# A change to a kernel

A Trainium2 kernel in Tile. Each change is traced through the code before it is run; then its result is given, and at the end why.

## The inputs

From the reference program:

~~~python
D_MODEL = 1024
BATCH = 1
SEQ = 512
DEPTH = 2
N_A_LAYERS = DEPTH // 2
N_B_LAYERS = DEPTH - N_A_LAYERS
CHUNK = 128
GMLP_WIDTH = 2 * D_MODEL
GMLP_GROUPS = 16
GMLP_GROUP_DIM = GMLP_WIDTH // GMLP_GROUPS
N_HEADS = 16
HEAD_DIM = D_MODEL // N_HEADS
Q_BLOCK = 128
FFN_HIDDEN = -(-8 * D_MODEL // (3 * 256)) * 256
EPS = 1e-6
DEPTH_2 = 1
D_PLE = 256
M_HEADS = 4
M_QK = 128
M_V = 256
M_WIDTH = M_HEADS * M_V
M_CHUNK = 64
CONV_W = 4
A_HEADS = 8
A_DH = 64
A_WIDTH = A_HEADS * A_DH
IDX_HEADS = 8
IDX_DH = 64
TOPK_MAX = 256
REL_BUCKETS = 32
REL_MAX_DIST = 128
D_MIX = M_WIDTH + A_WIDTH
PROJ_SIZES = [
    M_HEADS * M_QK,
    M_HEADS * M_QK,
    M_WIDTH,
    M_WIDTH,
    M_WIDTH,
    2 * M_HEADS,
    A_WIDTH,
    A_WIDTH,
    A_WIDTH,
    A_WIDTH,
    IDX_HEADS * IDX_DH,
    IDX_DH,
    IDX_HEADS,
]
PROJ_TOTAL = int(sum(PROJ_SIZES))
SPLIT_POINTS = [int(v) for v in np.cumsum(PROJ_SIZES)[:-1]]
_drawn_inputs = setup_inputs
def setup_inputs(seed=0):
    out = dict(first_inputs(seed))
    for name, value in second_inputs(seed + 1).items():
        if name != "x":
            out[name + "_2"] = value
    return out
def setup_inputs(seed=0):
    import zlib
    import numpy as np
    out = dict(_drawn_inputs(seed))
    spreads = {}
    factors = {'pre_mix_g': 2.991,
     'post_ffn_g': 2.735,
     'a_b_in': 8.0,
     'a_ln_g': 8.0,
     'a_ln_b': 48.082,
     'kv_ada_b': 7.92,
     'kv_norm_g': 3.852,
     'k_norm_g': 8.0,
     'b_q_norm_g': 6.575,
     'rel_bias_2': 3.218,
     'm_norm_2': 3.551}
    for name, (base, spread) in spreads.items():
        noise = np.random.default_rng([zlib.crc32(name.encode()), seed]).standard_normal(out[name].shape)
        drawn = base * np.exp(spread * noise) if base else spread * noise
        out[name] = __import__('jax').numpy.asarray(drawn.astype(out[name].dtype))
    for name, factor in factors.items():
        out[name] = (out[name] * factor).astype(out[name].dtype)
    return out
~~~

## The kernel

This version passes the check below. Parts that the changes do not touch are left out, as marked.

~~~python
from contextlib import ExitStack
import math
import numpy as np
import concourse.bass as bass
from concourse import mybir
F32 = mybir.dt.float32
F32R = mybir.dt.float32r
BF16 = mybir.dt.bfloat16
AF = mybir.ActivationFunctionType
ALU = mybir.AluOpType
AX = mybir.AxisListType
P = 128
# ... lines 13 to 15 left out
KD = 8
GW = 2048
FH = 2816
KF = 22
EPS = 1e-6
RAW = 4
# ... lines 22 to 26 left out
NKB = 8
# ... lines 28 to 31 left out
GU = (0, 3)
DT = (4, 4)
# ... lines 34 to 55 left out
def _vecs(parts):
    out, at = [], 0
# ... lines 58 to 62 left out
def _bucket(dist):
    me = 16
# ... lines 65 to 78 left out
        for at, v in pairs:
# ... lines 80 to 151 left out
def body(tc, nc, a):
    V, S_, G, PE = nc.vector, nc.scalar, nc.gpsimd, nc.tensor
    with ExitStack() as es:
        pc = es.enter_context(tc.tile_pool(name="c", bufs=1))
        pw = es.enter_context(tc.tile_pool(name="w", bufs=4))
        ph = es.enter_context(tc.tile_pool(name="h", bufs=16))
        pt_ = es.enter_context(tc.tile_pool(name="t", bufs=TB))
        psm = es.enter_context(tc.tile_pool(name="sm", bufs=8))
        ps = es.enter_context(tc.tile_pool(name="ps", bufs=4, space=bass.MemoryType.PSUM))
        dr = es.enter_context(tc.tile_pool(name="dr", bufs=1, space=bass.MemoryType.DRAM))
# ... lines 162 to 167 left out
        def tile_of(pool, tag, dt=F32, n=512, bufs=None, p=P):
            kw = {} if bufs is None else {"bufs": bufs}
            return pool.tile([p, n], dt, tag=tag, name=nm(tag), **kw)[:]
        def T(dt=F32):
            return tile_of(pt_, "t", dt)
        def H(dt=F32R):
            return tile_of(ph, "h", dt)
        def small():
            return tile_of(psm, "sm", n=32)
        def junk():
            return tile_of(pc, "junk", BF16)
        def acc():
            return tile_of(ps, "acc")
        def tp():
            return tile_of(ps, "tp")
# ... lines 183 to 187 left out
        def row(src):
            t = tile_of(prow[0], "row", bufs=nrow[0])
            nc.sync.dma_start(t, src.broadcast_to((P, 512)))
            return t
        def scratch(shape, dt=F32):
            return dr.tile(shape, dt, name=nm("scr"))
# ... lines 194 to 201 left out
        modc = pc.tile([P, 112], F32, name="modc")
        gcol = pc.tile([P, 8 * 12], F32, name="gcol")
        kgain = pc.tile([P, 1], F32, name="kgain")
        cact = []
# ... lines 206 to 208 left out
        def load_w(src, n=1024):
            raw = tile_of(pw, "raw", n=1024, bufs=RAW)
            nc.sync.dma_start(raw[:, 0:n], src)
            return raw
        def wsplit(src, n=1024, share=0, alloc=None, raw=None):
            if raw is None:
                raw = load_w(src, n)
            hi, lo = [alloc(F32R) if alloc else tile_of(pw, q, F32R, 1024) for q in ("whi", "wlo")]
            S_.activation(hi[:, 0:n], raw[:, 0:n], AF.Copy)
            lo_n[0] += 1
            e = G if share and lo_n[0] % share == 0 else V
            e.tensor_sub(lo[:, 0:n], raw[:, 0:n], hi[:, 0:n].bitcast(F32))
            return hi, lo
        ADA = []
        for l in range(2):
            for v in ((2, 4, 3, 5) if l == 0 else (1, 0, 2, 4, 3, 5)):
                ADA += [(l * 48 + v * 8 + j) for j in range(8)]
            if l == 0:
# ... lines 227 to 248 stand in the diff
                    if len(done) % 8 == 0:
                        V.tensor_add(modc[:, col - 7:col + 1], modc[:, col - 7:col + 1], vc("adab", col - 7, 8))
                ada_next[0] += 1
        def need(c0):
            while c0 + 7 not in done:
                fill()
            return modc[:, c0:c0 + 8]
        gnext = [0]
        def newg():
            g = gcol[:, gnext[0] * 8:gnext[0] * 8 + 8]
            gnext[0] += 1
            return g
        def gain(csc, gname):
            sc = need(csc)
            g = newg()
            V.scalar_tensor_tensor(g, sc, 1.0, vc(gname, 0, 8), ALU.add, ALU.mult)
            return g
        def gb_row(cg, gname):
            gm = need(cg)
            g = newg()
            V.tensor_mul(g, gm, vc(gname, 0, 8))
            pt = tp()
            PE.transpose(pt[0:8, 0:P], g, ident[:])
            r = T()[0:8, 0:P]
            S_.activation(r, pt[0:8, 0:P], AF.Copy)
            scr = scratch([8, P])
            nc.sync.dma_start(scr[:], r)
            t = tile_of(pc, "gb", n=D)
            nc.sync.dma_start(t, scr[:].rearrange("j p -> (j p)").unsqueeze(0).broadcast_to((P, D)))
            return t
        def rsq(out, ss, scale):
            S_.activation(out, ss, AF.Sqrt, bias=epsc[0:out.partition_size(), :], scale=scale)
            V.reciprocal(out, out)
        def norm_rows(xr, out):
            ss = small()
            for h in range(2):
                S_.activation(junk(), xr[h], AF.Square, accum_out=ss[:, h:h + 1])
# ... lines 286 to 289 left out
        def to_T(ts, xn, g, sh, hi, lo, js=range(KD), spill=None):
# ... lines 291 to 293 left out
            for q, j in enumerate(js):
# ... lines 295 to 297 left out
                src = pt[:, (q % per) * n:(q % per + 1) * n]
                for i, t in enumerate(ts):
                    PE.transpose(src[:, i * P:(i + 1) * P], xn[t][j // 4][:, (j % 4) * P:(j % 4 + 1) * P], ident[:])
                if g is None:
                    S_.activation(hi[j][:, c], src, AF.Copy)
                    V.tensor_sub(lo[j][:, c], src, hi[j][:, c].bitcast(F32))
                    continue
                if spill is not None and q % per == per - 1:
                    raw, f = T(), T()
                    part = [(j - per + 1 + i, slice(i * n, (i + 1) * n)) for i in range(per)]
                    for i, s in part:
                        S_.activation(f[:, s], pt[:, s], AF.Identity, scale=g[:, i:i + 1], bias=sh[:, i:i + 1])
                    V.tensor_copy(raw, pt)
                    nc.gpsimd.dma_start(spill[j - per + 1:j + 1, :, c].rearrange("j p n -> p j n"), b3(raw, per))
                    for i, s in part:
                        V.tensor_copy(hi[i][:, c], f[:, s])
                        V.tensor_sub(lo[i][:, c], f[:, s], hi[i][:, c].bitcast(F32))
                if spill is not None:
                    continue
                if f is None:
                    f = T()
                fj = f[:, (q % per) * n:(q % per + 1) * n]
                if sh is None:
                    S_.activation(fj, src, AF.Copy, scale=g[:, j:j + 1])
                else:
                    S_.activation(fj, src, AF.Identity, scale=g[:, j:j + 1], bias=sh[:, j:j + 1])
                V.tensor_copy(hi[j][:, c], fj)
                V.tensor_sub(lo[j][:, c], fj, hi[j][:, c].bitcast(F32))
        def hpair():
            return [H() for _ in range(KD)], [H() for _ in range(KD)]
# ... lines 328 to 331 left out
        def gemm_a(h, w, n, evac, m=P, group=0, nfill=0, share=0):
            hi, lo = h
            i = 0
            while i < n:
                run = list(range(i, min(n, i + (group if i == 0 and group else 1))))
                ws, accs = [], []
                if len(run) == 1:
                    ws.append(wsplit(w[i], KD * m, share))
                    accs.append(tp() if group and i == group else acc())
                    fill(nfill if i >= 10 or not group else 0)
                    for k in range(KD):
                        mm3(accs[0][0:m], ws[0][0][:, k * m:(k + 1) * m], ws[0][1][:, k * m:(k + 1) * m],
                            hi[k], lo[k], k == 0, k == KD - 1)
                else:
                    raws = []
                    for q in run:
                        accs.append(acc())
                        raws.append(load_w(w[q], KD * m))
                        ws.append([tile_of(pw, q_, F32R, 1024) for q_ in ("whi", "wlo")])
                        S_.activation(ws[-1][0], raws[-1], AF.Copy)
                    for nh, c in enumerate((slice(0, 256), slice(256, 512))):
                        for k in range(KD):
                            for (wh, _), pt in zip(ws, accs):
                                PE.matmul(pt[:, c], wh[:, k * P:(k + 1) * P], hi[k][:, c], start=nh == k == 0, stop=False)
                                PE.matmul(pt[:, c], wh[:, k * P:(k + 1) * P], lo[k][:, c], start=False, stop=False)
                        for (wh, wl), pt, raw in zip(ws, accs, raws):
                            if nh == 0:
                                V.tensor_sub(wl, raw, wh.bitcast(F32))
                            for k in range(KD):
                                PE.matmul(pt[:, c], wl[:, k * P:(k + 1) * P], hi[k][:, c], start=False,
                                          stop=nh == 1 and k == KD - 1)
# ... lines 363 to 369 stand in the diff
            for gi in groups:
                tm = nch if head and gi == groups[0] else tail if gi == groups[-1] else 0
                accs = [acc() for _ in range(NT)]
                def part(t, c, wh, wl):
                    for kk in range(2):
                        k = 2 * c + kk
                        mm3(accs[t], hi[k][:, t * P:(t + 1) * P], lo[k][:, t * P:(t + 1) * P],
# ... lines 377 to 390 stand in the diff
                for t in range(NT):
                    for c, wh, wl in ws:
                        part(t, c, wh, wl)
                    evac(gi, t, accs[t])
        def chunks_a(h, w, n, evac):
            hi, lo = h
            def chunk(q):
                st = []
                def step(ws, k):
                    if k == 0:
                        st.append(acc())
                    c = slice(k * P, (k + 1) * P)
                    mm3(st[0], ws[0][:, c], ws[1][:, c], hi[k], lo[k], k == 0, k == KD - 1)
                    if k == KD - 1:
                        evac(q, st[0])
                return w[q], KD, step
            return [chunk(q) for q in range(n)]
        def chunks_b(h, w, g, kt, evac):
            hi, lo = h
            accs = []
            def chunk(c):
                def step(ws, n):
                    t, kk = n // 2, n % 2
                    k = 2 * c + kk
                    if k == 0:
                        accs.append(acc())
                    r = slice(t * P, (t + 1) * P)
                    o = slice(kk * 512, (kk + 1) * 512)
                    mm3(accs[t], hi[k][:, r], lo[k][:, r], ws[0][:, o], ws[1][:, o], k == 0, k == kt - 1)
                    if k == kt - 1:
                        evac(g, t, accs[t])
                return w[g, c], 2 * NT, step
            return [chunk(c) for c in range(kt // 2)]
        def between(chunks, share=1):
            todo = [(i, ch[2], n) for i, ch in enumerate(chunks) for n in range(ch[1])]
            ws = {}
            owed = [0.0]
            def go(n=None):
                owed[0] = len(todo) if n is None else owed[0] + n
                while owed[0] >= 1 and todo:
                    owed[0] -= 1
                    i, step, k = todo.pop(0)
                    for j in (i, i + 1):
                        if j < len(chunks) and j not in ws:
                            ws[j] = wsplit(chunks[j][0], share=share)
                    step(ws[i], k)
            return go
        def split(f, alloc=None, scale=1.0, out=None):
            h, l = out or [(alloc or H)(F32R) for _ in range(2)]
            S_.activation(h, f, AF.Copy, scale=scale)
            if scale == 1.0:
                V.tensor_sub(l, f, h.bitcast(F32))
            else:
                V.scalar_tensor_tensor(l, f, scale, h.bitcast(F32), ALU.mult, ALU.subtract)
            return h, l
        def post(gb, xsrc, xdst, alloc, done):
            ss = small()
            yg = {}
            def evac(g, t, pt):
                yg[t, g] = T()
                S_.activation(junk(), pt, AF.Square, accum_out=ss[:, 2 * t + g:2 * t + g + 1])
                V.tensor_mul(yg[t, g], pt, gb[:, g * 512:(g + 1) * 512])
                if g == 1:
                    rows = slice(t * P, (t + 1) * P)
                    xr = [alloc(), alloc()]
                    for h in range(2):
                        nc.sync.dma_start(xr[h], xsrc[rows, h * 512:(h + 1) * 512])
                    r = ss[:, 8 + t:9 + t]
                    V.tensor_add(r, ss[:, 2 * t:2 * t + 1], ss[:, 2 * t + 1:2 * t + 2])
                    rsq(r, r, 1.0 / D)
                    for h in range(2):
                        V.scalar_tensor_tensor(xr[h], yg[t, h], r, xr[h], ALU.mult, ALU.add)
                        nc.gpsimd.dma_start(xdst[rows, h * 512:(h + 1) * 512], xr[h])
                    xn = [yg[t, 0], yg[t, 1]]
                    norm_rows(xr, xn)
                    done(t, xn)
            return evac
        def halves(h, mod, spill=None):
            xn, gs = {}, []
            def done(t, n):
                if not gs:
                    gs.extend(mod())
                xn[t] = n
                if t % 2:
                    to_T((t - 1, t), xn, *gs, *h, spill=spill)
            return done
        def ffn(l, h, xsrc, xdst, gb, nxt):
            with tc.tile_pool(name=f"f{l}", bufs=44) as pf:
                def F(dt=F32):
                    return tile_of(pf, "s", dt)
                hh, hl = [], []
                pend = {}
                def evac(i, pt):
                    if i % 2 == 0:
                        pend[0] = T()
                        S_.activation(pend[0], pt, AF.Silu)
                    else:
                        s = pend[0]
                        V.tensor_mul(s, s, pt)
# ... lines 490 to 498 stand in the diff
        plscr = scratch([NT, 2, P, 512])
        accs = [acc() for _ in range(NT)]
        h = hpair()
        with tc.tile_pool(name="l0", bufs=20) as p0:
            prow[0] = p0
            def L(dt=F32):
                return tile_of(p0, "s", dt)
            def L2(dt=F32):
                return tile_of(p0, "d", dt, D, bufs=11)
            EVA = (0, 0)
# ... lines 509 to 514 left out
            for k in range(2):
                wpl.append(load_w(a["w_pl"][k, 0]))
# ... lines 517 to 528 left out
            bscr = scratch([8, 640])
            ada0, raws = {}, {}
            for k in range(PRE):
                ada0[k] = [ada_load(col, L2()) for col in (8 + k, k)]
                if k < 4:
                    raws[k] = load_w(a["w_v"][0, k // 2] if k % 2 == 0 else a["w_u"][k // 2])
# ... lines 535 to 537 left out
            ss = small()
            def embed(t, g):
# ... lines 540 to 543 left out
                ple[t, g] = T()
# ... lines 545 to 548 left out
            def norm2(t):
# ... lines 550 to 552 left out
                for i in range(4):
# ... lines 554 to 557 left out
                    else:
                        S_.activation(c, c, AF.Copy, scale=ri)
            def squares(t):
                for q in range(2):
                    S_.activation(junk(), xn[t][q], AF.Square, accum_out=ss[:, 2 * t + q:2 * t + q + 1])
# ... lines 563 to 572 left out
                cact.append(tile_of(pca, "cact", n=D))
# ... lines 574 to 655 left out
            def ev_u0(i, pt, alloc):
                us[i] = alloc()
                S_.activation(us[i], pt, AF.Gelu_apprx_tanh, bias=vc("bu", i))
# ... lines 659 to 662 left out
            gemm_b(h, a["w_v"], range(1, 4), KD, ev_v, nfill=2, raws=early_w)
            mv = small()
            for t in range(NT):
                V.bn_aggr(mv[:, 2 * t:2 * t + 2], stats[:, t, :, :])
            S_.activation(mv[:, 8:12], mv[:, 1:8:2], AF.Sqrt, bias=epsc[:], scale=1.0)
            V.reciprocal(mv[:, 8:12], mv[:, 8:12])
            def layer_norm(g):
                gr, br = row(a["lng"][g]), row(a["lnb"][g])
                for t in range(NT):
                    v = vt[t, g]
                    V.scalar_tensor_tensor(v, v, mv[:, 2 * t:2 * t + 1], gr, ALU.subtract, ALU.mult)
                    V.scalar_tensor_tensor(v, v, mv[:, 8 + t:9 + t], br, ALU.mult, ALU.add)
            tril = p0.tile([P, P], F32, tag="tril", name="tril", bufs=1)
# ... lines 676 to 678 left out
            def ready(g):
                rows[g] = L()
                nc.sync.dma_start(rows[g], a["wsT"][g])
                V.tensor_mul(b3(rows[g], 4), b3(rows[g], 4), tril[:].unsqueeze(1).broadcast_to((P, 4, P)))
                layer_norm(g)
            def ev_u(i, pt):
# ... lines 685 to 690 left out
                if i not in us:
                    ev_u0(i, pt, T)
# ... lines 693 to 697 left out
                y = T()
                V.tensor_add(b3(y, NT), b3(sp, NT), rows["bs"][:, o].unsqueeze(1).broadcast_to((P, NT, P)))
# ... lines 700 to 703 left out
                yh.append(both[0])
                yl.append(both[1])
            def ev_u1(i, pt):
                for j in range(NU) if i == LATE else ():
                    ev_u(j, None)
                if i < LATE:
                    ev_u0(i + NU, pt, T)
                    late.append(i + NU)
# ... lines 712 to 714 left out
                    late.clear()
                    ev_u(i + NU, pt)
            late = []
            gemm_a(h, a["w_u"][NU:], 16 - NU, ev_u1, share=0)
            gb = gb_row(16, "qmg0")
            hf = hpair()
            gemm_b((yh, yl), a["w_ao"], range(2), 16,
                   post(gb, xs[0], xs[1], L, halves(hf, lambda: (gain(32, "pfg0"), need(24)))), tail=4,
                   nfill=1.5)
        xkeep = {}
        hk = []
        xT = scratch([KD, P, 512])
        def nxt0():
            hk.extend(hpair())
            return halves(hk, lambda: (gain(104, "kvg"), need(96)), xT)
        ffn(0, hf, xs[1], xs[2], lambda: gb_row(40, "qfg0"), nxt0)
        early.close()
        cmask = const("cmask", [P, P], "mask")
        def headnorm(out, alloc):
            st = {}
            def evac(g, t, pt):
                if t == 0:
                    st[g] = (tile_of(pc, "hn", n=64, bufs=2), {}, tile_of(pc, "gb", n=D))
                ss, raw, sq = st[g]
                sq = sq[:, (t % 2) * 512:(t % 2 + 1) * 512]
                S_.activation(sq, pt, AF.Square)
                raw[t] = alloc(g, t)
                V.reduce_sum(ss[:, t * 8:t * 8 + 8], b3(sq, 8), AX.X)
                S_.activation(raw[t], pt, AF.Copy)
                if t == NT - 1:
                    rsq(ss[:, 32:64], ss[:, 0:32], 1.0 / 64)
                    for q in range(NT):
                        r = ss[:, 32 + q * 8:40 + q * 8]
                        V.tensor_mul(b3(raw[q], 8), b3(raw[q], 8), r.unsqueeze(2).broadcast_to((P, 8, 64)))
                        out[q, g] = raw[q]
            return evac
        def vsplit(g, t, pt, alloc, done):
            for q in range(2):
                o = alloc(g * 2 + q, t)
                ov = o.rearrange("p (a b d) -> p a b d", a=2, b=4)
                src = pt[:, q * 256:(q + 1) * 256].rearrange("p (a b d) -> p a b d", a=2, b=2)
                S_.activation(ov[:, :, 0:4:3, :], src, AF.Copy)
                V.tensor_sub(ov[:, :, 1, :], src[:, :, 0, :], ov[:, :, 0, :].bitcast(F32))
                V.tensor_sub(ov[:, :, 2, :], src[:, :, 1, :], ov[:, :, 3, :].bitcast(F32))
                done(g * 2 + q, t, o)
        def logsig(out, xin, n, tmpa):
            V.scalar_tensor_tensor(tmpa, xin, -1.0, xin, ALU.mult, ALU.max)
            S_.activation(tmpa, tmpa, AF.Exp, scale=-1.0)
            S_.activation(tmpa, tmpa, AF.Ln, bias=onec[0:n, :], scale=1.0)
# ... lines 764 to 767 left out
        VL = 3
        FL1 = (10, 0, 2, 3, 2)
        FL2 = (1, 4, 3, 2, 1)
        FL3 = (0, 4, 1, 3, 4)
        def pt_tiles(pool, bufs=1):
            return [pool.tile([P, 1280], F32R, tag=f"pt{q}", name=nm("pt"), bufs=bufs)[:] for q in range(2)]
        TOP, BOT = slice(0, 64), slice(64, 128)
        def stack(src, alloc):
            s0, s1 = alloc(F32R), alloc(F32R)
            for a_, me, ot in ((s0, TOP, BOT), (s1, BOT, TOP)):
# ... lines 778 to 797 stand in the diff
            for t in range(NT):
                PE.transpose(pt[:, t * P:(t + 1) * P], d[t, pr // 4][:, c:c + P], ident[:])
            return pt
        def ptiles(palloc, hd):
            p1, p2, p3 = (palloc(hd) for _ in range(3))
            return [p2[:, 384:512], p1[:, 0:256], p2[:, 0:384], p3]
        def attention(heads, prep, vd, md, palloc, ptalloc, out, go, FILL, done=None):
            qk = {}
            def scores(hd):
                pr, hv = hd // 2, hd % 2
                qs_, kh, kl = qk[pr][hv]
                st, st01 = small(), None
                bias, ptile = ahead.pop(hd)
                ptile = ptile or ptiles(palloc, hd)
                for i in SO:
# ... lines 813 to 824 left out
                    for q, (c0, c1, m) in enumerate(bias(i, p)):
# ... lines 826 to 828 left out
                    S_.activation(p, p, AF.Exp, scale=-1.0, bias=last, accum_out=st[:, 8 + i:9 + i])
                return ptile, st
            def normalise(ptile, st):
                for i in range(NT):
                    V.reciprocal(st[:, 12 + i:13 + i], st[:, 8 + i:9 + i])
                    if i in NA:
                        S_.activation(ptile[i], ptile[i], AF.Copy, scale=st[:, 12 + i:13 + i])
# ... lines 836 to 851 left out
            def values(hd, pts, o):
                hv, hq = hd % 2, hd % 4
                me = slice(64 * hv, 64 * hv + 64)
                ot = slice(64 - 64 * hv, 128 - 64 * hv)
                po = tp()
                for q, pt in enumerate(pts):
# ... lines 858 to 861 left out
                tmp = T()
                S_.activation(tmp[me], po[ot], AF.Copy)
                V.tensor_add(o[me], po[me], tmp[me])
            heads = list(heads)
# ... lines 866 to 872 left out
            for n, hd in enumerate(heads):
# ... lines 874 to 884 left out
                    normalise(*pend)
                go(FILL[3])
                if hd % 2 == 0:
                    o = out(hd // 2)
                values(hd, pts, o)
                if hd % 2 and done:
                    done(hd // 2)
                go(FILL[4])
            go()
        with tc.tile_pool(name="x", bufs=1) as px:
# ... lines 895 to 901 stand in the diff
                for pr in range(4 * g, 4 * g + 4):
                    pt = pair_t(kt_, pr)
# ... lines 904 to 911 stand in the diff
                if q < 2:
                    vt_[t, q] = o
                else:
                    nc.gpsimd.dma_start(vscr[(q - 2) * NT + t], o.bitcast(F32))
            gemm_b(hk, a["w_k"], range(2), KD, headnorm(kt_, ka), head=True, hshare=KH, then={1: lambda: kdone(0)})
            dcol = []
            dscr = scratch([16, 512])
            def forget():
                raw = load_w(a["w_f"], KD * 16)[:, 0:KD * 16]
                w3 = tile_of(pw, "whi", F32R, 1024)[:, 0:KD * 48]
                wv, rv = (q.rearrange("p (k n) -> p k n", k=KD) for q in (w3, raw))
# ... lines 923 to 926 left out
                for k in range(KD):
                    for q in range(2):
                        PE.matmul(pt[0:48], w3[:, k * 48:(k + 1) * 48], hk[q][k], start=k == q == 0,
                                  stop=k == KD - 1 and q == 1)
                f, f2, f3, dd, on = (tile_of(px, "q", bufs=8) for _ in range(5))
                G.memset(on[0:16], 1.0)
                S_.activation(f2[0:16], pt[32:48], AF.Copy)
                V.scalar_tensor_tensor(f[0:16], pt[0:16], vc("fb", 0)[0:16, :], f2[0:16], ALU.add, ALU.add)
                logsig(f2[0:16], f[0:16], 16, f3[0:16])
                V.tensor_tensor_scan(dd[0:16], on[0:16], f2[0:16], 0.0, ALU.mult, ALU.add)
                V.tensor_scalar_mul(f[0:16], dd[0:16], -1.0)
                nc.sync.dma_start(dscr[:], f[0:16])
            forget()
# ... lines 940 to 958 stand in the diff
            os_ = {}
            oh, ol = {}, {}
            def oa(pr):
                os_[pr] = H(F32)
                return os_[pr]
            def md_fox(hd):
                dr_ = row(dscr[hd:hd + 1, :])
                dg = T()
                G.tensor_add(b3(dg, NT), b3(dr_, NT), cmask[:].unsqueeze(1).broadcast_to((P, NT, P)))
                def bias(i, p):
                    r = [(0, i * P, dr_[:, 0:i * P])] if i else []
                    return r + [(i * P, (i + 1) * P, dg[:, i * P:(i + 1) * P])]
                return bias, None
            gates = {}
            def gated(pr):
                gates[pr, "n"] = gates.get((pr, "n"), 0) + 1
                if gates[pr, "n"] == 2:
                    s = gates[pr]
                    V.scalar_tensor_tensor(s, s, 1.0, os_[pr], ALU.add, ALU.mult)
                    oh[pr], ol[pr] = split(s, H, 0.5)
            def pair_done(pr):
                gated(pr)
                if pr in (VL, VL + 2):
                    q = 2 + (pr - VL) // 2
                    for t in range(NT):
                        vt_[t, q] = tile_of(px, "v", F32R, bufs=8)
                        nc.sync.dma_start(vt_[t, q].bitcast(F32), vscr[(q - 2) * NT + t])
            def ev_g(pr, pt):
                s = T() if pr > 3 else H(F32)
                S_.activation(s, pt, AF.Tanh, scale=0.5)
                gates[pr] = s
                gated(pr)
            def qk(dt):
                return tile_of(px, "qk", dt, bufs=NQB)
            def pa(hd):
                return H(F32) if hd % 2 else T()
            def fprep(pr):
                q, k = stack(pair_t(qt_, pr), qk), kload(pr)
                return (q[0], *k[0:2]), (q[1], *k[2:4])
            attention(range(8), fprep, vt_, md_fox, pa, lambda: pt_tiles(px), oa,
                      between(chunks_b(hx, a["w_q"], 1, KD, headnorm(qt_, qa)) + chunks_a(hx, a["w_g"], NG, ev_g)), FL1, pair_done)
            gb = gb_row(64, "qmg1")
            gf, sf = gain(80, "pfg1"), need(72)
            hf = []
            def fox_done(t, n):
                if t == 1:
                    hf.extend(hpair())
# ... lines 1006 to 1008 left out
            ev_wo = post(gb, xs[2], xs[3], lambda: tile_of(px, "hm", F32, bufs=16), fox_done)
            attention(range(8, 16), fprep, vt_, md_fox, lambda hd: qa(0, 0) if hd % 2 else T(),
                      lambda: pt_tiles(px), oa,
                      between(chunks_a(hx, a["w_g"][NG:], 8 - NG, lambda i, pt: ev_g(i + NG, pt))
                              + chunks_b((oh, ol), a["w_o"], 0, KD, ev_wo)), FL2, pair_done)
            gemm_b((oh, ol), a["w_o"], range(1, 2), KD, ev_wo, tail=4, share=OS)
        h = []
        def nxt1():
            h.extend(hpair())
            return halves(h, lambda: (vc("nin", 0, 8), None))
        ffn(1, hf, xs[3], xs[4], lambda: gb_row(88, "qfg1"), nxt1)
        with tc.tile_pool(name="z", bufs=NZ) as pz:
            prow[0] = pz
            nrow[0] = 3
            def Z(dt=F32):
                return tile_of(pz, "s", dt, n=516)[:, 0:512]
            def qk2(dt):
                return tile_of(pz, "qk", dt, bufs=NQK)
            bscr2 = scratch([8, P * 640])
            for hd in range(8):
                nc.sync.dma_start(bscr2[hd].rearrange("(p m) -> p m", p=P), bscr[hd:hd + 1, :].broadcast_to((P, 640)))
            iq, ik, gt = [], [], []
            def ev_ix(i, pt):
                if i < 4:
                    iq.append(stack(pt, Z))
                else:
# ... lines 1035 to 1037 left out
                    ik.append(split(k_, Z))
                    gt.append(T())
                    V.tensor_scalar_add(gt[0][64:128], pt[64:128], vc("bgate", 0)[64:128, :])
            gemm_a(h, a["w_ix"], 5, ev_ix, group=4)
            g = gt[0]
            iwt = T()
            S_.activation(iwt[0:12], g[96:108], AF.Copy, scale=8.0 ** -0.5)
# ... lines 1045 to 1050 left out
            lf, lt, la, lm, on = T(), T(), T(), T(), T()
# ... lines 1052 to 1054 left out
            V.tensor_tensor_scan(lt[0:4], on[0:4], lf[0:4], 0.0, ALU.mult, ALU.add)
            S_.activation(la[0:4], g[64:68], AF.Copy)
            V.tensor_sub(la[0:4], la[0:4], lt[0:4])
            V.tensor_tensor_scan(lm[0:4], on[0:4], la[0:4], 0.0, ALU.mult, ALU.max)
            V.tensor_add(lt[0:4], lt[0:4], lm[0:4])
            V.tensor_scalar_mul(lm[0:4], lm[0:4], -1.0)
            mscr = scratch([4, 512])
            nc.sync.dma_start(mscr[:], lm[0:4])
            am = pc.tile([P, 2, NT, 4], F32, name="am")
            def gates_T():
                pt = tp()
                for q, src in enumerate((la, lt)):
                    for t in range(NT):
                        o_ = (q * NT + t) * 4
                        PE.transpose(pt[:, o_:o_ + 4], src[0:4, t * P:(t + 1) * P], ident[0:4, 0:4])
                V.tensor_copy(am[:], pt[:, 0:32].rearrange("p (q t h) -> p q t h", q=2, t=NT))
                S_.activation(am[:, 1, :, :], am[:, 1, :, :], AF.Exp, scale=-1.0)
# ... lines 1072 to 1090 stand in the diff
            gemm_a(h, a["w_aqk"], 2, ev_a, share=2)
            masks = {}
            ikh, ikl = ik[0]
            for i in range(1, NT):
                n = (i + 1) * P
                qs = slice(i * P, (i + 1) * P)
                sc = Z()[:, 0:n]
                for hd in range(8):
                    qs_ = iq[hd // 2][hd % 2]
                    sp = tp()
                    PE.matmul(sp[:, 0:n], qs_[:, qs], ikh[:, 0:n], start=True, stop=False)
                    PE.matmul(sp[:, 0:n], qs_[:, qs], ikl[:, 0:n], start=False, stop=True)
                    r = T()[:, 0:n]
                    S_.activation(r, sp[:, 0:n], AF.Relu, scale=0.125)
# ... lines 1105 to 1107 left out
                    else:
                        V.scalar_tensor_tensor(sc, r, w, sc, ALU.mult, ALU.add)
                V.tensor_add(sc[:, n - P:n], sc[:, n - P:n], cmask[:])
                masks[i] = sc
            gemm_a(h, a["w_aqk"][2:8], 6, lambda i, pt: ev_a(i + 2, pt), share=0)
            gemm_b(h, a["w_av"], range(1), KD, lambda g, t, pt: vsplit(0, t, pt, lambda q, t: Z(F32R), aset), share=2)
            az = []
            def silu2(pt):
                s = T()
                S_.activation(s, pt, AF.Tanh, scale=0.5)
                V.scalar_tensor_tensor(s, s, 1.0, pt, ALU.add, ALU.mult)
                return s
            def ev_az(i, pt):
                s = Z()
                S_.activation(s, pt, AF.Tanh, scale=0.5)
                V.scalar_tensor_tensor(s, s, 1.0, pt, ALU.add, ALU.mult)
                az.append(s)
            gemm_a(h, a["w_az"], 4, ev_az, share=1)
            for i in range(1, NT):
                sc = masks[i]
                st = small()
# ... lines 1129 to 1131 left out
                V.tensor_scalar(sc, sc, -2e38, NEG, ALU.is_gt, ALU.mult)
            os_ = {}
            def md_dsa(hd):
                t = tile_of(prow[0], "row", bufs=3)
                b = bscr2[hd:hd + 1, :]
                nc.sync.dma_start(t, bass.AP(b.tensor, b.offset + 127, [[639, P], [1, 512]]))
                ptile = ptiles(lambda hd: Z() if hd % 2 else T(), hd)
                for i, p in enumerate(ptile):
# ... lines 1140 to 1145 left out
            hscr = scratch([4, P, 512])
            gscr = scratch([NT, 2, P, 512])
            gg = {}
            mnr = {}
            def ev_o(g, t, pt):
                if t == 0:
                    mnr[0] = row(a["mnorm"][g])
                s = Z()
                S_.activation(s, pt, AF.Tanh, scale=0.5)
                V.scalar_tensor_tensor(s, s, 1.0, mnr[0], ALU.add, ALU.mult)
                gg[t, g] = s
            def ev_z(g, t, pt):
# ... lines 1158 to 1164 stand in the diff
            attention(range(8), aprep, av, md_dsa, None, lambda: pt_tiles(pz, 2), oa2,
                      between(chunks_b(h, a["w_mo"], 0, KD, ev_o) + chunks_b(h, a["w_mz"], 0, KD, ev_z)), FL3)
            for pr in range(4):
                o = os_[pr]
                V.scalar_tensor_tensor(o, o, 0.5, az[pr], ALU.mult, ALU.mult)
                nc.sync.dma_start(hscr[pr], o)
            def moz(g):
                gemm_b(h, a["w_mo"], [g], KD, ev_o, share=1)
                gemm_b(h, a["w_mz"], [g], KD, ev_z, share=3)
            mqk = []
            def ev_qk(i, pt):
                c = T()
                j, isk = i // 2, i % 2
                w = [vc("conv", tap * 8 + isk * 4 + j) for tap in range(4)]
                S_.activation(c, pt, AF.Copy, scale=w[3])
                for tap in range(3):
                    s = 3 - tap
                    V.scalar_tensor_tensor(c[:, s:512], pt[:, 0:512 - s], w[tap], c[:, s:512], ALU.mult, ALU.add)
                s = silu2(c)
                mqk.append(split(s, Z, 0.5 * 128 ** -0.5 if isk else 0.5))
            gemm_a(h, a["w_mqk"], 8, ev_qk, share=MQ)
# ... lines 1186 to 1188 left out
            def ev_mv(g, t, pt):
                for q in range(2):
                    o = tile_of(pz, "s", F32R, n=516)
# ... lines 1192 to 1194 left out
                    G.tensor_copy(o[:, 256:258], onec[:].broadcast_to((P, 2)))
                    mvt[t, g * 2 + q] = o
            num = {}
            def m_scores(hd):
# ... lines 1199 to 1202 left out
                for s in range(NT):
# ... lines 1204 to 1206 left out
                    w = T()
                    ac = am[:, 0, s, hd:hd + 1]
                    G.tensor_add(w[:, 0:P], mr[:, s * P:(s + 1) * P], cmT[:])
                    S_.activation(w[:, 0:P], w[:, 0:P], AF.Exp, bias=ac)
                    if n > P:
                        S_.activation(w[:, P:n], mr[:, (s + 1) * P:512], AF.Exp, bias=ac)
# ... lines 1213 to 1220 left out
            def m_values(hd, pp):
                g = hd // 2
                for t in range(NT):
# ... lines 1224 to 1231 left out
                    if hd % 2 == 0:
                        num[g, t] = T()
# ... lines 1234 to 1283 left out
            hx = []
# ... lines 1285 to 1393 left out
~~~

## The check

Each version is built for the chip and then run in the instruction-level simulator with its race detector on. The run must end, and the outputs must be finite and agree with the reference within bounds. A version can fail by a data race, a semaphore race, a deadlock, NaN or inf, wrong values, a read of memory that it has not written, or a refusal by the build. The simulator fills memory that was never written with NaN and refuses most reads of bytes that still belong to an earlier tile. Tile gives a tile its slot at its first write; tiles of one tag take their slots in the order in which the code first writes them, while other ready work may be reordered; a deadlock over slots is found when the kernel is built.

## Change 1, to the kernel above

~~~diff
--- before.py
+++ after.py
@@ -227,22 +227,34 @@
                 ADA += [96 + 8 + j for j in range(8)] + [96 + j for j in range(8)]
         ada_next = [0]
         done = []
-        def ada_load(col, raw=None):
+        def ada_load(col, raw=None, half=None):
+            if half:
+                raw = [half(), half()]
+                for q in range(2):
+                    nc.sync.dma_start(raw[q], a["ada"][col][:, q * 512:(q + 1) * 512])
+                return col, raw
             if raw is None:
                 raw = tile_of(pw, "raw", n=1024, bufs=RAW)
             nc.sync.dma_start(raw, a["ada"][col])
             return col, raw
         def ada(col, raw):
+            if isinstance(raw, list):
+                s = small()
+                for q in range(2):
+                    V.scalar_tensor_tensor(raw[q], raw[q], 1.0, cact[0][:, q * 512:(q + 1) * 512], ALU.mult, ALU.mult,
+                                           accum_out=s[:, q:q + 1])
+                V.tensor_add(modc[:, col:col + 1], s[:, 0:1], s[:, 1:2])
+                return
             V.scalar_tensor_tensor(raw, raw, 1.0, cact[0], ALU.mult, ALU.mult, accum_out=modc[:, col:col + 1])
         held = []
         frac = [0.0]
-        def fill(n=1):
+        def fill(n=1, half=None, depth=1):
             frac[0] += n
             while frac[0] >= 1:
                 frac[0] -= 1
                 if ada_next[0] < len(ADA):
-                    held.append(ada_load(ADA[ada_next[0]]))
-                if len(held) > 1 or ada_next[0] >= len(ADA) and held:
+                    held.append(ada_load(ADA[ada_next[0]], half=half))
+                if len(held) > depth or ada_next[0] >= len(ADA) and held:
                     col, raw = held.pop(0)
                     ada(col, raw)
                     done.append(col)
@@ -363,7 +375,7 @@
                 for q, pt in zip(run, accs):
                     evac(q, pt)
                 i += len(run)
-        def gemm_b(h, w, groups, kt, evac, head=False, tail=0, nfill=0, share=0, raws=(), hshare=1, then={}, each=None):
+        def gemm_b(h, w, groups, kt, evac, head=False, tail=0, nfill=0, share=0, raws=(), hshare=1, then={}, each=None, half=None):
             hi, lo = h
             nch = kt // 2
             groups = list(groups)
@@ -377,14 +389,14 @@
                             wh[:, kk * 512:(kk + 1) * 512], wl[:, kk * 512:(kk + 1) * 512], k == 0, k == kt - 1)
                 for c in range(nch - tm):
                     wh, wl = wsplit(w[gi, c], share=share, raw=raws.pop(0) if raws else None)
-                    if 0 < c < nch - 1:
-                        fill(nfill)
+                    if 0 < c < nch - (2 if half else 1):
+                        fill(nfill, half, 3 if half else 1)
                     for t in range(NT):
                         part(t, c, wh, wl)
                     if c == 0 and gi in then:
                         then[gi]()
                     if each:
-                        each()
+                        each(c)
                 ws = []
                 for c in range(nch - tm, nch):
                     ws.append((c, *wsplit(w[gi, c], share=hshare if tm == nch else share)))
@@ -490,9 +502,9 @@
                         a_, b_ = split(s, F)
                         hh.append(a_)
                         hl.append(b_)
-                gemm_a(h, a[f"w_gu{l}"], 2 * KF, evac, group=4, nfill=1.25, share=GU[l])
+                gemm_a(h, a[f"w_gu{l}"], 2 * KF, evac, group=4, nfill=1.5, share=GU[l])
                 gb = gb()
-                gemm_b((hh, hl), a[f"w_dn{l}"], range(2), KF, post(gb, xsrc, xdst, F, nxt()), tail=DT[l], nfill=2)
+                gemm_b((hh, hl), a[f"w_dn{l}"], range(2), KF, post(gb, xsrc, xdst, F, nxt()), tail=DT[l], nfill=1.5, half=None if l else lambda: H(F32))
         xs = [a["x"]] + [scratch([T_, D]) for _ in range(4)]
         early = ExitStack()
         pca = early.enter_context(tc.tile_pool(name="ca", bufs=1))
@@ -778,20 +790,18 @@
                 S_.activation(a_[me], src[me], AF.Copy)
                 V.tensor_sub(a_[ot], src[me], a_[me].bitcast(F32))
             return s0, s1
-        def spread(d, at, hi, lo):
-            for q, (src, half) in zip(at, ((hi, TOP), (lo, TOP), (hi, BOT), (lo, BOT))):
-                nc.gpsimd.dma_start(d[q].rearrange("(a p) n -> p a n", a=2),
-                                    src[half].unsqueeze(1).broadcast_to((64, 2, 512)))
         def loader(alloc, src, n, last):
             got = {}
             def load(pr):
                 for p_ in range(pr, min(pr + 2, last)):
                     if p_ not in got:
                         got[p_] = [alloc(F32R) for _ in range(n)]
-                        for q in range(n):
-                            nc.sync.dma_start(got[p_][q].bitcast(F32), src[p_, q])
+                        for q, half, s in src(p_):
+                            nc.sync.dma_start(got[p_][q][half].bitcast(F32), s)
                 return got[pr]
             return load
+        def keys(d, at):
+            return [(at[2 * hv + q], ot, d[q, me]) for hv, me in enumerate((TOP, BOT)) for q in range(2) for ot in (TOP, BOT)]
         def pair_t(d, pr):
             pt = tp()
             c = (pr % 4) * P
@@ -895,7 +905,7 @@
             prow[0] = px
             nrow[0] = 2
             kt_, qt_, vt_ = {}, {}, {}
-            kscr, vscr = scratch([8, 4, P, 512]), scratch([8, P, 512])
+            kscr, vscr = scratch([8, 2, P, 512]), scratch([8, P, 512])
             def ka(g, t):
                 return tile_of(px, "k", bufs=NKB)
             def kdone(g):
@@ -904,8 +914,9 @@
                     hi, lo = T(F32R), T(F32R)
                     S_.activation(hi, pt, AF.Copy, scale=kgain[:])
                     V.scalar_tensor_tensor(lo, pt, kgain[:], hi.bitcast(F32), ALU.mult, ALU.subtract)
-                    spread(kscr[pr], range(4), hi.bitcast(F32), lo.bitcast(F32))
-            kload = loader(lambda dt: tile_of(px, "k", dt, bufs=NKB), kscr, 4, 8)
+                    for q, part in enumerate((hi, lo)):
+                        nc.gpsimd.dma_start(kscr[pr, q], part.bitcast(F32))
+            kload = loader(lambda dt: tile_of(px, "k", dt, bufs=NKB), lambda pr: keys(kscr[pr], range(4)), 4, 8)
             def va(q, t):
                 return tile_of(px, "v", F32R, bufs=8) if q < 2 else tile_of(px, "q", F32R, bufs=8)
             def vdone(q, t, o):
@@ -940,19 +951,26 @@
             hx = [[tile_of(px, "hm", F32R, bufs=16) for _ in range(KD)] for _ in range(2)]
             gm, sm = gain(56, "pmg1"), need(48)
             spilled = []
-            def unspill():
-                j = len(spilled)
-                if j < KD:
-                    spilled.append(T())
-                    nc.sync.dma_start(spilled[j], xT[j])
-                if j:
-                    f = spilled[j - 1]
-                    S_.activation(f, f, AF.Identity, scale=gm[:, j - 1:j], bias=sm[:, j - 1:j])
-                    V.tensor_copy(hx[0][j - 1], f)
-                    V.tensor_sub(hx[1][j - 1], f, hx[0][j - 1].bitcast(F32))
+            def spill_load():
+                spilled.append(T())
+                nc.sync.dma_start(spilled[-1], xT[len(spilled) - 1])
+            def unspill(c):
+                if c in (0, 3):
+                    return
+                for _ in range(2):
+                    j = len(hdone)
+                    hdone.append(j)
+                    f = spilled[j]
+                    S_.activation(f, f, AF.Identity, scale=gm[:, j:j + 1], bias=sm[:, j:j + 1])
+                    V.tensor_copy(hx[0][j], f)
+                    V.tensor_sub(hx[1][j], f, hx[0][j].bitcast(F32))
+                    if len(spilled) < KD:
+                        spill_load()
+            hdone = []
+            for _ in range(3):
+                spill_load()
             gemm_b(hk, a["w_vv"], range(2), KD, lambda g, t, pt: vsplit(g, t, pt, va, vdone),
                    then={0: lambda: kdone(1)}, each=unspill)
-            unspill()
             def qa(g, t):
                 return tile_of(px, "q", bufs=8)
             gemm_b(hx, a["w_q"], range(1), KD, headnorm(qt_, qa), share=QS)
@@ -1072,19 +1090,14 @@
             av = {}
             def aset(q, t, o):
                 av[t, q] = o
-            ascr = scratch([4, 6, P, 512])
+            ascr = scratch([4, 4, P, 512])
             def ev_a(i, pt):
                 hi, lo = split(pt, T, (0.125, 1.0)[i % 2])
                 hi, lo = hi.bitcast(F32), lo.bitcast(F32)
                 d = ascr[i // 2]
-                if i % 2 == 0:
-                    for q, half in enumerate((TOP, BOT)):
-                        ot = (BOT, TOP)[q]
-                        nc.gpsimd.dma_start(d[3 * q, half], hi[half])
-                        nc.gpsimd.dma_start(d[3 * q, ot], lo[half])
-                else:
-                    spread(d, (1, 2, 4, 5), hi, lo)
-                if i == 1:
+                for q, part in enumerate((hi, lo)):
+                    nc.gpsimd.dma_start(d[2 * (i % 2) + q], part)
+                if i == 0:
                     columns()
                 if i == 3:
                     gates_T()
@@ -1158,7 +1171,11 @@
                 s = silu2(pt)
                 V.scalar_tensor_tensor(s, s, 0.25, gg[t, g], ALU.mult, ALU.mult)
                 nc.sync.dma_start(gscr[t, g], s)
-            qkload = loader(qk2, ascr, 6, 4)
+            def qsrc(pr):
+                d = ascr[pr]
+                return ([(0, TOP, d[0, TOP]), (0, BOT, d[1, TOP]), (3, BOT, d[0, BOT]), (3, TOP, d[1, BOT])]
+                        + keys(d[2:4], (1, 2, 4, 5)))
+            qkload = loader(qk2, qsrc, 6, 4)
             def aprep(pr):
                 t = qkload(pr)
                 return t[0:3], t[3:6]
~~~

### Trace

1. Hunks in the diff's order.
 - `ada_load`/`ada`/`fill`: an optional pair of half tiles, a `small()` for two partial sums, and a parameter `depth`.
 - `gemm_b`: parameter `half`, with fills at `0 < c < nch - 2` and depth 3 when set; `each(c)`.
 - `ffn`: nfill 1.25→1.5 in `gemm_a` and 2→1.5 in the down product; layer 0 passes `half=lambda: H(F32)` (tag "h", 16 slots).
 - `spread` removed; `loader` takes a source function; `keys` added.
 - `kscr` shrinks to [8,2,P,512] and `kdone` stores hi and lo once each.
 - `unspill` works in pairs, with three loads ahead in tag "t".
 - `ascr` becomes [4,4,P,512]; `columns()` runs at i == 0; `qsrc` added.

2. Key layout. The old `spread` put hi TOP, lo TOP, hi BOT and lo BOT into tiles 0 to 3, each in both halves. `keys` yields `(at[2 * hv + q], ot, d[q, me])`. For hv=0, q=0 that is tile 0, both halves, from `d[0, TOP]` = hi TOP. For hv=1, q=1 it is tile 3 from `d[1, BOT]` = lo BOT. All four tiles get both 64-partition halves, and each source is [64,512]. This closes on `for ot in (TOP, BOT)`.

3. Query layout. Old plane 0 was hi TOP over lo TOP; plane 3 was lo BOT in TOP and hi BOT in BOT. `qsrc` gives (0,TOP,d[0,TOP]), (0,BOT,d[1,TOP]), (3,BOT,d[0,BOT]), (3,TOP,d[1,BOT]), where `d[2 * (i % 2) + q]` puts query hi, lo in planes 0, 1 and key hi, lo in 2, 3. `keys(d[2:4], (1, 2, 4, 5))` fills the other four tiles. All six are fully written, and the values match.

4. Does `unspill` cover all eight tiles? `w_vv` has kt=8, so nch=4 and tail 0; c takes 0..3 in two groups. `if c in (0, 3): return` leaves c=1, 2 in each group: four calls of two, j = 0..7. Loads: three up front; after j=0 the fourth, and so on; `if len(spilled) < KD` stops at eight. At j, `spilled[j]` was loaded three steps earlier. `hx` is complete before `gemm_b(hx, a["w_q"], ...)`. TB is not printed, so the pressure on tag "t" cannot be totalled. The body of `columns` is left out, so its new position is not judged.

5. Are the half operands legal? `a["ada"][col][:, q * 512:(q + 1) * 512]` is [P,512] into an H slot of 512 fp32. VectorE multiplies in place with `cact[0]`, sums into two columns of `s`, and adds them into `modc`. All of it is SBUF and fp32. In-place use at equal addresses has no offset overlap. It closes.

6. How many fills run, and is `held` empty when it must be? ADA holds 32 + 16 + 48 = 96 columns. Printed fills before ffn(0):
 - `w_v` groups 1..3, nch=4: c=1,2 with nfill 2, so 12.
 - `w_ao`, nch=8: group 0 has c=1..6, giving 9; group 1, tail 4, has c=1..3, giving 4.5.
 - Total 25.5.
 `need(24)` wants ADA positions 16..23 done, which takes 25 fills at depth 1; it is just met and adds none. Lines left out in the first stage could hold further fills; the count below uses the printed ones.

7. Cross-check with the passing code. `gemm_a` fills for i=10..43, 34 × 1.25 = 42.5. The down product has nch=11: c=1..9 in group 0 and c=1..6 in group 1, 15 × 2 = 30. The total is 98. At depth 1 the 96th fill loads the last column and the 97th pops it, so 97 suffice and `held` ends empty. That agrees with `early.close()`, which closes the pool of `cact` straight after ffn(0).

8. The new count. `gemm_a`: 34 × 1.5 = 51, running total 76.5, so 76 fills, with one raw tile held. The down product: group 0 `0 < c < 9` gives 8 trips, group 1 `range(7)` gives c=1..6, so 14 × 1.5 = 21, running total 97.5, so 97 fills.
 - Fill 77: held becomes 2, no pop at depth 3.
 - Fill 78: held becomes 3.
 - Fill 79: becomes 4, pops the old raw, 3 left.
 - Fills 80..95: load one, pop one, 3 left.
 - Fill 96: loads ADA[95], pops, 3 left.
 - Fill 97: nothing to load, pops, 2 left.
 Draining takes fill 99. ADA[94] and ADA[95] (columns 94 and 95) stay loaded: four H tiles.

9. Does something pop them before H slots are needed? In group 1, t=1, `done` calls `mod()`, that is `gain(104, ...)` and `need(96)`. Those columns are ADA positions 32..47, finished long ago, so `while c0 + 7 not in done` makes no trip. `need(56)`, `need(48)`, `need(64)`, `need(80)` and `need(72)` also find their columns done. The next fill in the printed code is in ffn(1)'s `gemm_a`, at i=10.

10. What happens to the H slots? `hk.extend(hpair())` names 16 tiles, first written in `to_T` at t=1 by `V.tensor_copy(hi[i][:, c], f[:, s])` and the matching subtraction for all 16. The halves were written earlier in code, so 4 + 16 = 20 tiles face 16 slots. The tiles of `hf` are already finished. Four `hk` tiles must wait for the release of the held halves.

11. Could the two late `ada` calls be pulled forward, since other ready work may be reordered? Their first instruction has `accum_out=s[:, q:q + 1]`, the first write of a `small()` tile, tag "sm". In code that comes after `norm_rows` of the remaining row tiles and after every `st = small()` of both attention calls and of the second `post`. Tiles of one tag are first written in code order, so `s` cannot go ahead of them. Those `st` tiles are fed by scores over keys from `gemm_b(hk, a["w_k"], ...)`, which needs all of `hk`. The cycle is `hk` slots → held halves → `ada` → `s` → attention's `st` → `hk`. The old whole-row `ada` wrote its sum straight into `modc` and had no such ordering.

12. A second consequence: the late `ada` reads `cact[0]` after `early.close()`. If that pool's space waits for all accessors, later pools over it wait too; how the builder treats such a read is not shown. It is met no earlier than the slot cycle can be established.

13. Weighing. The layout changes hold. The printed counts leave two columns held and a slot cycle on every schedule, found when the kernel is built. The reservation is that two or more fills in the omitted first stage would drain the queue; the exact fit of 25.5 to `need(24)` and of 98 to the required 97 speaks against it. The forecast is a deadlock over the "h" slots.

Verdict before the run: it deadlocks (chance of passing: 36 in 100).

### Result

The version deadlocked.

~~~text
DeadlockException: Deadlock detected!
Tile cmaskT_13685 (needed by I-13686, InstDMACopy from kernel.py::186) is waiting for a slot of tag 'mask' of pool 'c' (bufs=1); all of that tag's slots are held by cmask_5464.
Tile h803_4391 (needed by I-5300, InstTensorCopy from kernel.py::325) is waiting for a slot of tag 'h' of pool 'h' (bufs=16); all of that tag's slots are held by h797_4385, h798_4386, h799_4387, h800_4388, h801_4389, h802_4390, h805_4393, h806_4394, h807_4395, h808_4396, h809_4397, h810_4398, h932_5047, h933_5048, h935_5055, h936_5056.
Tile acc1030_5619 (needed by I-5629, InstMatmult from kernel.py::341) is waiting for a slot of tag 'acc' of pool 'ps' (bufs=4); all of that tag's slots are held by acc1008_5471, acc1009_5472, acc1010_5473, acc1011_5474.
Tile whi1056_5759 (needed by I-5761, InstActivation from kernel.py::217) is waiting for a slot of tag 'whi' of pool 'w' (bufs=4); all of that tag's slots are held by whi1022_5495, whi1035_5625, whi1050_5699, whi1053_5729.
Tile raw1116_5991 (needed by I-5992, InstDMACopy from kernel.py::211) is waiting for a slot of tag 'raw' of pool 'w' (bufs=4); all of that tag's slots are held by raw1055_5757, raw1065_5812, raw1096_5877, raw1111_5951.
If the tiles on a line above must be live at the same time, raise bufs= for their tag or give some of them another tag.
  line 1407, in kernel: with tile.TileContext(nc) as tc:
~~~

## Trying a fix

Steps 8 to 11 found this. The "h" line shows it: h932, h933, h935 and h936 are the halves of ADA[94] and ADA[95], left in `held`; the other twelve holders belong to `hk`, as does the waiting h803. The repair tried here is to empty `held` before `hk` is written.

~~~diff
--- before.py
+++ after.py
@@ -255,5 +255,5 @@
                 if ada_next[0] < len(ADA):
                     held.append(ada_load(ADA[ada_next[0]], half=half))
-                if len(held) > depth or ada_next[0] >= len(ADA) and held:
+                while len(held) > depth or ada_next[0] >= len(ADA) and held:
                     col, raw = held.pop(0)
                     ada(col, raw)
~~~

Fill 96 loads ADA[95] and pops one column as before, and fill 97 now pops all three columns still held, at c=6 of group 1, before that group's evacuations write `hk` and before `early.close()`. Each `small()` of these sums also comes ahead of the later `st` tiles. Depth 3 still holds until the list ends. The fill count is close, but the four named halves agree with it. The main risk is a second fault hidden so far, likely in the pressure on tag "t" or the moved `columns()`. Chance of passing: 76 in 100.

The patched version passed the check.

The run confirms that no slot cycle is left and that the check finds no second fault behind it; the patched version was not run on a chip. The patch cures the fault for the check: `held` is empty after fill 97. It shortens the distance in code between the last loads and their sums: the last three sums now all fall in fill 97, right after the fill that loads ADA[95]. Raising `nfill` of layer 0's down product until fill 99 is reached would also do, though untried.

## Why change 1 failed

Tile gives a slot at a tile's first write and keeps the first writes of one tag in code order. So a loaded buffer must have its last use reachable without the tiles that wait for its slot. Before the change the prefetched columns lay in tag "raw", at depth 1 the printed fills emptied `held`, and the sums went straight into `modc`, with no `small()` tile to order them.

On a chip. The build stops while the instructions are being ordered, so no program exists and nothing reaches a chip.

The trace in hindsight. The forecast of a deadlock over the "h" slots was right, and steps 8, 10 and 11 decided it. The counts hold: 25.5 + 51 + 21 = 97.5, hence 97 fills, against 25.5 + 42.5 + 30 = 98 before the change. The four halves named by the message are two columns, which answers the doubt in step 13 about fills in left-out lines. The message has no line for tag "sm", so the link through `small()` in step 11 is read from the code and not reported by the build; no run separates it from the closed pool of step 12. One detail of step 9 is false: `done` calls `mod()` at t=0, under `if not gs`, and only `to_T` waits for t=1; no count changes by it. Step 4 left the pressure on tag "t" and the moved `columns()` open; the patched version keeps both hunks and passes, though no run tested either alone. The late read of `cact[0]` in step 12 is absent from the patched version, since `held` is drained before `early.close()`.

To carry over. When a prefetch queue is deepened or its buffers move to a shared tag, count the loads still held after the last call. Check that each is consumed in code before the tiles that need its slot are first written, or that its later use depends on nothing that waits for those tiles, the code order of another tag's first writes included.
